# A change to a kernel

A Trainium2 kernel in raw Bass. Each change is traced through the code before it is run; then its result is given, and at the end why.

## The inputs

From the reference program:

~~~python
D_MODEL = 1024
BATCH = 1
SEQ = 512
DEPTH = 2
GRID_W = 64
CTX_LEN = 256
HEAD_DIM = 64
NA_HEADS = 4
NA_WIN_R = 8
NA_WIN_C = 16
ML_HEADS = 4
ML_CONV = 3
ML_CHUNK = 128
MLA_HEADS = 8
MLA_NOPE = 64
MLA_ROPE = 32
MLA_V = 64
Q_LORA = 384
KV_LORA = 256
NA_W = NA_HEADS * HEAD_DIM
ML_W = ML_HEADS * HEAD_DIM
MLA_W = MLA_HEADS * MLA_V
D_MIX = NA_W + ML_W + MLA_W
D_FF = -(-8 * D_MODEL // (3 * 256)) * 256
ROPE_BASE = 10000.0
EPS = 1e-6
Q_BLOCK = 128
NA_SCALE = HEAD_DIM ** -0.5
MLA_SCALE = (MLA_NOPE + MLA_ROPE) ** -0.5
IN_SPLITS = (NA_W, NA_W, NA_W, ML_W, ML_W, ML_W, ML_W, 4 * ML_HEADS, Q_LORA, KV_LORA, MLA_ROPE)
IN_OFFSETS = tuple(sum(IN_SPLITS[:i + 1]) for i in range(len(IN_SPLITS) - 1))
D_IN = sum(IN_SPLITS)
kernel_name = 'hybrid_na_mlstm_mla_dit_block'
_drawn_inputs = setup_inputs
def setup_inputs(seed: int = 0) -> dict:
    key = jax.random.key(seed)
    ks = jax.random.split(key, 24)
    D = D_MODEL
    def nrm(k, shape, s):
        return jax.random.normal(k, shape, jnp.float32) * s
    lin = jnp.linspace(3.0, 6.0, ML_HEADS, dtype=jnp.float32)
    zer = jnp.zeros((ML_HEADS,), jnp.float32)
    gate_base = jnp.concatenate([zer, lin, zer, lin])[None, :]
    return {
        'x': nrm(ks[0], (BATCH, SEQ, D), 1.0),
        'c': nrm(ks[1], (BATCH, D), 1.0),
        'ctx': nrm(ks[2], (BATCH, CTX_LEN, D), 1.0),
        'c_ctx': nrm(ks[3], (D,), 1.0),
        'w_mod': nrm(ks[4], (DEPTH, D, 6 * D), 0.5 * D ** -0.5),
        'b_mod': nrm(ks[5], (DEPTH, 6 * D), 0.02),
        'g_mix': 1.0 + nrm(ks[6], (DEPTH, D), 0.05),
        'g_ffn': 1.0 + nrm(ks[7], (DEPTH, D), 0.05),
        'w_in': nrm(ks[8], (DEPTH, D, D_IN), D ** -0.5),
        'b_gate': gate_base + nrm(ks[9], (DEPTH, 4 * ML_HEADS), 0.1),
        'na_qk_gain': 1.0 + nrm(ks[10], (DEPTH, 2, HEAD_DIM), 0.05),
        'na_rpb': nrm(ks[11], (DEPTH, NA_HEADS, 2 * NA_WIN_R - 1, 2 * NA_WIN_C - 1), 0.2),
        'ml_conv_w': nrm(ks[12], (DEPTH, ML_CONV, 2 * ML_W), ML_CONV ** -0.5),
        'ml_conv_b': nrm(ks[13], (DEPTH, 2 * ML_W), 0.02),
        'ml_head_gain': 1.0 + nrm(ks[14], (DEPTH, ML_HEADS, HEAD_DIM), 0.05),
        'mla_gq': 1.0 + nrm(ks[15], (DEPTH, Q_LORA), 0.05),
        'mla_gkv': 1.0 + nrm(ks[16], (DEPTH, KV_LORA), 0.05),
        'w_uq': nrm(ks[17], (DEPTH, Q_LORA, MLA_HEADS * (MLA_NOPE + MLA_ROPE)), Q_LORA ** -0.5),
        'w_ukv': nrm(ks[18], (DEPTH, KV_LORA, MLA_HEADS * (MLA_NOPE + MLA_V)), KV_LORA ** -0.5),
        'mla_qk_gain': 1.0 + nrm(ks[19], (DEPTH, 2, MLA_NOPE + MLA_ROPE), 0.05),
        'w_out': nrm(ks[20], (DEPTH, D_MIX, D), D_MIX ** -0.5),
        'w_ffn_in': nrm(ks[21], (DEPTH, D, 2 * D_FF), D ** -0.5),
        'w_ffn_out': nrm(ks[22], (DEPTH, D_FF, D), D_FF ** -0.5),
    }
def setup_inputs(seed=0):
    import zlib
    import numpy as np
    out = dict(_drawn_inputs(seed))
    spreads = {}
    factors = {'g_mix': 6.633,
     'na_qk_gain': 8.0,
     'na_rpb': 8.0,
     'ml_conv_b': 36.826,
     'ml_head_gain': 8.0,
     'mla_gq': 8.0,
     'mla_gkv': 8.0,
     'mla_qk_gain': 8.0}
    for name, (base, spread) in spreads.items():
        noise = np.random.default_rng([zlib.crc32(name.encode()), seed]).standard_normal(out[name].shape)
        drawn = base * np.exp(spread * noise) if base else spread * noise
        out[name] = __import__('jax').numpy.asarray(drawn.astype(out[name].dtype))
    for name, factor in factors.items():
        out[name] = (out[name] * factor).astype(out[name].dtype)
    return out
~~~

## The kernel

This version passes the check below. Parts that the changes do not touch are left out, as marked.

~~~python
import concourse.bass as bass
from concourse import mybir
from contextlib import ExitStack
import numpy as np
D_MODEL, SEQ, CTX_LEN, DEPTH = 1024, 512, 256, 2
TOK = CTX_LEN + SEQ
GRID_W, HEAD_DIM = 64, 64
NA_HEADS, NA_WIN_R, NA_WIN_C = 4, 8, 16
ML_HEADS, ML_CHUNK = 4, 128
MLA_HEADS, NOPE, ROPE, V_DIM = 8, 64, 32, 64
QK_DIM = NOPE + ROPE
Q_LORA, KV_LORA = 384, 256
# ... lines 13 to 15 left out
P = 128
KT = D_MODEL // P
# ... lines 18 to 30 left out
UW = 1024
NA_V, NA_QK, NA_OUT = 0, 2, 6
ML_G, ML_QK, ML_O, ML_V, ML_QK1 = 8, 9, 11, 13, 15
MA_CKV, MA_CQ, MA_KR, MA_V, MA_OUT = 17, 19, 22, 25, 30
ML_OUT, MA_HEAD = (23, 26), (24, 27, 28, 29)
# ... lines 36 to 53 left out
RING = 3
RING_AT = 20832
SCOPES = RING_AT + RING * UW + 512
C_GMIX, C_GFFN, C_BMOD = 0, 8, 16
C_NAQ, C_NAK = 64, 66
C_GI, C_GF, C_GM = 67, 68, 69
# ... lines 60 to 67 stand in the diff
    fp32, fp32r, bf16 = mybir.dt.float32, mybir.dt.float32r, mybir.dt.bfloat16
    ALU, ACT, AX = mybir.AluOpType, mybir.ActivationFunctionType, mybir.AxisListType
    es = ExitStack()
    with es:
        def sb(name, shape, dt=fp32, stack=es):
            return stack.enter_context(nc.sbuf_tensor(name, shape, dt))
        def sem(name):
            return es.enter_context(nc.semaphore(name))
        hhi = sb("hhi", [P, KT, TOK], fp32r)
        hlo = sb("hlo", [P, KT, TOK], fp32r)
        whi = sb("whi", [P, 2, UW], fp32r)
        wlo = sb("wlo", [P, 2, UW], fp32r)
        psum = es.enter_context(nc.psum_tensor("psum", [P, 8 * 512], fp32))
        def bank(n):
            return psum[:, 512 * n:512 * n + 512]
# ... lines 83 to 143 left out
        def ma_scope(a):
            d = dict(cqhi=a("cqhi", [P, 3, TOK], fp32r), cqlo=a("cqlo", [P, 3, TOK], fp32r),
                     ckhi=a("ckhi", [P, 2, TOK], fp32r), cklo=a("cklo", [P, 2, TOK], fp32r),
                     sqk=a("masqk", [P, TOK]), sqq=a("masqq", [P, TOK]), kr=a("krraw", [P, TOK]),
# ... lines 148 to 156 left out
        RNG, NRM, NA, ML, MA, FF = (scope(f) for f in (ring_scope, norm_scope, na_scope, ml_scope, ma_scope, ff_scope))
# ... lines 158 to 168 left out
        lc = sb("lc", [P, DEPTH, NCOL])
# ... lines 170 to 182 left out
        xin = [sem(f"xin{k}") for k in range(KT)]
        cin_in, const_in, csil_zero = sem("cond_in"), sem("const_in"), sem("csil_zero")
        cols_in = sem("cols_in")
        rope_in, dirm_read = sem("rope_in"), sem("dirm_read")
        mod0_in = [sem(f"mod0_in{i}") for i in range(MOD_HEAD // 2)]
        ring_in = [sem(f"ring_in{i}") for i in range(RING)]
        small_in, mask_in = sem("small_in"), sem("mask_in")
        raw_full = [sem(f"raw_full{i}") for i in range(RAW)]
        hi_done, lo_done = sem("hi_done"), sem("lo_done")
        w_used = sem("w_used")
        pe_phase, act_phase, dve_phase = sem("pe_phase"), sem("act_phase"), sem("dve_phase")
        act_chain, dve_chain = sem("act_chain"), sem("dve_chain")
        mod_c, mod_row, mod_tr, mod_add = (sem(x) for x in ("mod_halves", "mod_rows", "mod_turned", "mod_added"))
        mod_sums, mod_red = sem("mod_sums"), sem("mod_reduced")
        sq_done, sq_used, st_done = sem("sq_done"), sem("sq_used"), sem("st_done")
        r_done, t_done, h_hi, h_lo = sem("r_done"), sem("t_done"), sem("h_hi"), sem("h_lo")
        s_ps, s_nmx, s_exp, s_rs, s_sc = (sem(x) for x in ("scores", "negmax", "exps", "inv_rowsum", "probs_scaled"))
        t_ps, pt_hi, pt_lo = sem("probsT"), sem("probsT_hi"), sem("probsT_lo")
        pv_ps, o_lo = sem("pv"), sem("o_lo")
        x_free = sem("x_free")
        ff_free = sem("ff_free")
        ff_sa, ff_uf, ff_uhi = sem("ff_silu"), sem("ff_prod"), sem("ff_uhi")
        ev_ps, ev_a = sem("ev_ps"), sem("ev_a")
        out_done = sem("out_done")
        sq2, rs2 = sem("head_squares"), sem("head_rsqrt")
        na_scaled = sem("na_scaled")
        nak_x, nav_x, nav_t, nav_lo = (sem(x) for x in ("na_keys_x", "na_values_out", "na_values_turned", "na_values_lo"))
        bias_ps, bias_ev, o_ps = sem("bias_ps"), sem("bias_ev"), sem("o_ps")
        ml_t, ml_a, ml_d = sem("ml_tensor"), sem("ml_scalar"), sem("ml_vector")
        bank_full = [sem(f"bank_full{i}") for i in range(4)]
        bank_free = [sem(f"bank_free{i}") for i in range(4)]
        k_proj, q_proj, k_sq, q_sq = sem("k_projected"), sem("q_projected"), sem("k_squares"), sem("q_squares")
        k_r, q_r, k_t, q_t = sem("k_rsqrt"), sem("q_rsqrt"), sem("k_scaled"), sem("q_scaled")
        q_read = sem("q_psum_read")
        k_hi, q_hi, k_lo, q_lo = sem("k_hi"), sem("q_hi"), sem("k_lo"), sem("q_lo")
        p_lo, av_x, col_max = sem("p_lo"), sem("values_x"), sem("col_max")
        o_rec, o_mul, o_hi, ma_v = sem("o_inverse"), sem("o_scaled"), sem("o_hi"), sem("v_hi")
        HG = D_FF // P
        def FFU(j):
            at = 0
            for g, n in enumerate(FF_GROUPS):
                if j < at + n:
# ... lines 225 to 230 left out
        def u0(l, off):
            return l * UNITS + off
# ... lines 233 to 372 left out
        K_PS = psum[:, 512 * 4 + 256:512 * 6]
# ... lines 374 to 389 left out
        def _(sp):
# ... lines 391 to 395 left out
            sp.dma_start(lc[:, :, :], cols).then_inc(cols_in, 16)
# ... lines 397 to 412 left out
            for n in range(0, MOD_HEAD, 2):
# ... lines 414 to 416 left out
                for half in range(2):
                    sp.dma_start(NRM["wm0"][:, HEAD_SLOT[c], 4 * half:4 * half + 4, :],
                                 w_mod[0, c, :, 4 * half:4 * half + 4, :]).then_inc(mod0_in[c], 16)
# ... lines 420 to 450 left out
        def _(pool):
            def lo(u, q, first=False):
# ... lines 453 to 455 left out
                for c in range(0, UW, UW // 4):
                    nc.gpsimd.tensor_tensor(wlo[:, q % 2, c:c + UW // 4], raw[:, q % RAW, c:c + UW // 4],
                                            whi[:, q % 2, c:c + UW // 4], ALU.subtract).then_inc(lo_done, 1)
# ... lines 459 to 464 left out
        def _(act):
            A = nc.scalar.activation
            chain, hi_next, nph, smalls = [0], [0], [0], [0]
            def seq(ins):
                chain[0] += 1
                ins.then_inc(act_chain, 1)
                act.wait_ge(act_chain, chain[0])
            def hi(u, q, first=False):
# ... lines 473 to 476 left out
                A(whi[:, q % 2, :], raw[:, q % RAW, :], ACT.Copy).then_inc(hi_done, 1)
# ... lines 478 to 629 left out
            def ml_act(l, full):
# ... lines 631 to 660 left out
                def v_of(i):
                    act.wait_ge(ml_t, T_(l, f"v{i}"))
                    A(va[:, 2 * i:2 * i + 2, :, 0:64],
                      bank((6, 7, 4)[i]).rearrange("p (t h d) -> p t h d", t=2, h=4), ACT.Copy).then_inc(ml_a, 1)
                def keys_of(pr, name, banks):
                    act.wait_ge(ml_t, T_(l, name))
# ... lines 667 to 676 left out
                act.wait_ge(ml_t, T_(l, "tm"))
# ... lines 678 to 685 left out
                act.wait_ge(ml_t, T_(l, "dec"))
                A(ML["dec"][:, :, :], bank(0)[:, 0:24].rearrange("p (x c) -> p x c", x=4), ACT.Copy).then_inc(ml_a, 1)
                def weights(i):
                    h, cs = ml_unit(l, i)
                    for d in range(2):
                        act.wait_ge(ml_t, T_(l, f"e{'ab'[d]}{i}"))
                        if d == 0 and i >= 2:
                            act.wait_ge(ml_t, T_(l, f"i{i - 2}"))
# ... lines 694 to 714 left out
                for i in range(MLU):
# ... lines 716 to 736 left out
                    if i == 7:
                        act.wait_ge(ml_a, A_(l, "raw_q0"))
                        A(MA["kr"][:, q0:], ML["raw"][:, 2, q0:], ACT.Square).then_inc(ml_a, 1)
# ... lines 740 to 744 left out
                act.wait_ge(ml_t, T_(l, "nk"))
# ... lines 746 to 749 left out
                act.wait_ge(ml_t, T_(l, "nq2"))
# ... lines 751 to 761 left out
            def latent_act(l, full):
# ... lines 763 to 765 left out
                rk, rq = MA["r"][:, 0, :], MA["r"][:, 1, :]
# ... lines 767 to 781 left out
                def v_hi(t):
# ... lines 783 to 785 left out
                    A(v_heads(hhi, t, 1), v[:, :, 1, :], ACT.Copy).then_inc(ma_v, 1)
                def k_square(h):
                    act.wait_ge(k_proj, G(h) + 1)
                    A(MA["sqk"][0:64, :], K_PS[0:64, :], ACT.Square).then_inc(k_sq, 1)
# ... lines 790 to 792 left out
                def k_rsqrt(h):
                    if G(h):
                        act.wait_ge(k_lo, G(h))
                    for x, (c0, c1) in enumerate(((CTX_LEN, TOK), (0, CTX_LEN))):
                        src, b = filled("sumk", h, x)
                        A(rk[:, c0:c1], src[:, 0:c1 - c0], ACT.Ln, bias=eps[:, 0:1], scale=1.0 / QK_DIM).then_inc(bank_free[b], 1)
                    act.wait_ge(bank_free[b], RINGS[l, "sumk", h, 1] // 4 + 1)
                    A(rk, rk, ACT.Exp, scale=-0.5).then_inc(k_r, 1)
                def q_rsqrt(h):
                    if G(h):
                        act.wait_ge(q_lo, G(h))
                    for x, cs in enumerate((XQ, CQ) if full else (XQ,)):
                        src, b = filled("sumq", h, x)
                        A(rq[:, cs], src[:, 0:cs.stop - cs.start], ACT.Ln, bias=eps[:, 0:1],
                          scale=1.0 / QK_DIM).then_inc(bank_free[b], 1)
                    act.wait_ge(bank_free[b], RINGS[l, "sumq", h, 1 if full else 0] // 4 + 1)
                    A(rq[:, 0:qw], rq[:, 0:qw], ACT.Exp, scale=-0.5).then_inc(q_r, 1)
                def k_round(h):
                    act.wait_ge(k_t, G(h) + 1)
                    A(MA["khi"][0:96, h % 2, :], rk[0:96, :], ACT.Copy).then_inc(k_hi, 1)
# ... lines 813 to 831 left out
                def o_round(h, x):
                    cs, ts = (XQ, CQ)[x], (slice(CTX_LEN, TOK), slice(0, CTX_LEN))[x]
                    act.wait_ge(o_mul, o_count(l, h, x) + 1)
                    A(hhi[:, h // 2, ts], MA["of"][:, cs], ACT.Copy).then_inc(o_hi, 1)
# ... lines 836 to 947 left out
        def _(pe):
            mm = nc.tensor.matmul
# ... lines 950 to 959 left out
            def unit(u):
                pe.wait_ge(lo_done, 4 * (u + 1))
                return whi[:, u % 2, :], wlo[:, u % 2, :]
            def tiles_of(x):
                return lambda k: x[:, k, :]
            def feature_unit(u, pair, rr, srch=None, srcl=None, m=P, nk=KT, at=0, done=True, tiles=None, last=None):
                srch, srcl = (tiles_of(hhi), tiles_of(hlo)) if srch is None else (srch, srcl)
                wh, wl = whi[:, u % 2, :], wlo[:, u % 2, :]
# ... lines 968 to 1085 left out
            def na_inputs(l, full):
                ua, ub = u0(l, NA_V), u0(l, NA_V) + 1
                for k in range(KT):
# ... lines 1089 to 1093 left out
                    if k % 4 == 0:
                        wh, wl = unit((ua, ub)[k // 4])
                    pe.wait_ge(h_lo, 16 * l + k + 1)
                    c = 256 * (k % 4)
                    for f in range(2):
                        a = slice(c + P * f, c + P * f + P)
                        mm3(bank(f), wh[:, a], wl[:, a], hhi[:, k, CTX_LEN:], hlo[:, k, CTX_LEN:], k == 0, k == KT - 1)
                        ins = mm3(bank(2 + f)[:, 0:CTX_LEN], wh[:, a], wl[:, a], hhi[:, k, 0:CTX_LEN], hlo[:, k, 0:CTX_LEN],
# ... lines 1102 to 1115 left out
                for g in range(16):
# ... lines 1117 to 1132 left out
                    if k == 0:
                        wh, wl = unit(u + j)
                    for r0, r1 in ranges(full or j):
                        ins = mm3(psum_pair(psum, 2 + j)[:, r0:r1], wh[:, P * k:P * k + P], wl[:, P * k:P * k + P],
                                  hhi[:, k, r0:r1], hlo[:, k, r0:r1], k == 0, k == KT - 1)
# ... lines 1138 to 1143 left out
            def na_second(l, full):
                u = u0(l, NA_QK) + 2
                unit(u)
# ... lines 1147 to 1152 left out
                unit(u + 1)
# ... lines 1154 to 1165 left out
            def att_pe(l):
                steps = PLAN[l, 0] + PLAN[l, 1]
                def scores(s, b, kind, t, a, pr):
# ... lines 1169 to 1173 left out
                    for r0, r1, at in rr:
                        for n, (q, k) in enumerate((("qhi", "khi"), ("qhi", "klo"), ("qlo", "khi"))):
                            for x in range(2):
                                half = slice(64 * x, 64 * x + 64)
                                ins = mm(score_bank(s + x)[:, r0:r1], queries(NA[q][half, pr, :], kind, t),
                                         NA[k][half, pr, r0 + at:r1 + at], start=n == 0, stop=n == 2)
# ... lines 1180 to 1187 left out
                def values(part, s, b, kind, t, a, pr):
                    tiles = (0, 1) if kind == "c" else (0, 1) + NA_VX[t]
                    half = len(tiles) // 2
# ... lines 1191 to 1194 left out
                    for k in (range(half), range(half, 2 * half))[part]:
# ... lines 1196 to 1210 left out
            def ml_pe(l, full):
# ... lines 1212 to 1220 left out
                        nmod[0] += 1
                for i, pair in enumerate((0, 1, 3, 0, 1)):
                    u = u0(l, ML_G) + i
                    unit(u)
                    if i >= 3:
# ... lines 1226 to 1242 stand in the diff
                                                  qk[pr][:, 1, P * c:P * c + P], ident)
                    ins.then_inc(ml_t, 1)
                def turn_out(pr, part, dst):
                    for n, c in enumerate(range(CT, TT) if part == "x" else range(CT)):
                        ins = nc.tensor.transpose(dst[:, P * n:P * n + P], ML["kt"][:, c, P * pr:P * pr + P], ident)
                    ins.then_inc(ml_t, 1)
                def exponents(i):
# ... lines 1250 to 1252 left out
                    for d in range(2):
# ... lines 1254 to 1256 left out
                        mm(dst, selr[:, x:x + P], ML["chi"][:, r0:r0 + w], start=True, stop=False)
                        mm(dst, selr[:, x:x + P], ML["clo"][:, r0:r0 + w], start=False, stop=False)
                        mm(dst, identb[:, :], dirmask[:, d, :].unsqueeze(1).broadcast_to([P, len(cs), P]),
                           start=False, stop=True).then_inc(ml_t, 1)
                def products(i):
# ... lines 1262 to 1265 left out
                    for n, c in enumerate(cs):
                        s = slice(P * c, P * c + P)
                        ins = mm(bank(0)[:, P * n:P * n + P], x[lo:lo + 64, 1, s], x[lo:lo + 64, 0, s], start=True, stop=True)
                    ins.then_inc(ml_t, 1)
                def intra(i):
# ... lines 1271 to 1273 left out
                    for d in range(2):
                        for n, c in enumerate(cs):
                            o = 65 * (len(cs) * d + n)
                            ins = mm(bank(4)[:, o:o + 65], e[:, i % 2, d, P * n:P * n + P], va[:, c, h, :], start=True, stop=True)
                    ins.then_inc(ml_t, 1)
                def inter(i):
# ... lines 1280 to 1284 left out
                    for d in range(2):
                        for n, c in enumerate(cs):
                            o, at = 65 * (len(cs) * d + n), CHUNKS[d].index(c)
                            st = ML["st"][lo:lo + 64, pr, at - 1, d, :] if at else ML["zero"][lo:lo + 64, :]
                            ins = mm(bank(1)[:, o:o + 65], qk[pr][lo:lo + 64, 0, P * c:P * c + P], st, start=True, stop=True)
                    ins.then_inc(ml_t, 1)
                def updates(pr, banks):
                    pe.wait_ge(ml_d, D_(l, f"kw{pr}"))
                    for d in range(2):
                        for n in range(TT - 1):
                            c = CHUNKS[d][n]
                            for a in range(2):
                                ins = mm(banks[d][64 * a:64 * a + 64, 65 * n:65 * n + 65], ML["kw"][:, d, c, 64 * a:64 * a + 64],
                                         va[:, c, 2 * pr + a, :], start=True, stop=True)
                    ins.then_inc(ml_t, 1)
                def latent_piece(j, r):
                    u = u0(l, MA_CKV) + j
                    whole = full or j < 2
                    if r[0]:
                        unit(u)
                        pe.wait_ge(ml_a, A_(l, ("raw_k0", "raw_k1", "raw_q0")[j - 1])) if j else pe.wait_ge(ml_d, D_(l, "s1"))
# ... lines 1306 to 1312 stand in the diff
                mods_one()
                pe.wait_ge(ml_a, A_(l, "ck0"))
                pe.wait_ge(ml_a, A_(l, "o1"))
                turn_keys(0, (bank(2), bank(3)))
                pe.wait_ge(ml_d, D_(l, "rows"))
                for c in range(TT):
# ... lines 1319 to 1321 left out
                ins.then_inc(ml_t, 1)
# ... lines 1323 to 1326 left out
                for x in range(4):
                    ins = mm(bank(0)[:, 6 * x:6 * x + 6], ML["sel2"][:, P * x:P * x + P], ML["small"][:, 3, :], start=True, stop=True)
                ins.then_inc(ml_t, 1)
# ... lines 1330 to 1334 left out
                for i in range(MLU):
# ... lines 1336 to 1338 left out
                    if i == 0:
                        unit(u)
# ... lines 1341 to 1354 left out
                    if i == 1:
                        unit(u + 1)
# ... lines 1357 to 1376 left out
                def sums(src, pair, rr, first, last):
                    for r0, r1 in rr:
                        ins = mm(psum_pair(psum, pair)[:, r0:r1], ones, MA[src][:, r0:r1], start=first, stop=last)
                    return ins
                unit(u0(l, MA_CQ) + 2)
# ... lines 1382 to 1384 left out
                sums("sqq", 3, ranges(True), False, True).then_inc(ml_t, 1)
# ... lines 1386 to 1391 left out
                for j in range(3):
                    pe.wait_ge(ml_a, A_(l, f"sqq{j}"))
                    sums(("kr", "sqk", "sqq")[j], 1, ranges(full), j == 0, j == 2).then_inc(ml_t, 1)
                unit(u0(l, MA_KR))
                pe.wait_ge(ml_a, A_(l, "root_k"))
                feature_unit(u0(l, MA_KR), 3, ranges(True))
            def latent_pe(l, full):
# ... lines 1399 to 1412 left out
                def out_tile(m):
                    u = u0(l, ML_OUT[m // 4])
                    wh, wl = unit(u)
                    if m == 0:
                        pe.wait_ge(ml_d, D_(l, "o1c" if full else "o1x"))
                    for x, (r0, r1) in enumerate(ranges(full)):
                        dst, b = fill("out", m, x)
                        for k in range(2):
                            c = 2 * P * (m % 4) + P * k
                            ins = mm3(dst[:, 0:r1 - r0], wh[:, c:c + P], wl[:, c:c + P], ML["o"][:, k, 0, r0:r1],
# ... lines 1423 to 1446 left out
                def values(h, i):
                    s = lat_step(l, h, i)
                    pe.wait_ge(p_lo, s + 1)
                    if i < TT:
                        if i == 0 and o_count(l, h, 0):
                            pe.wait_ge(o_mul, o_count(l, h, 0) - (1 if full and h else 0))
                        mm3(bank(AV_BANK), v_ones(hhi, h, i), v_ones(hlo, h, i), MA["phi"][:, s % 3, :],
                            MA["plo"][:, s % 3, :], i == 0, i == TT - 1).then_inc(av_x, 1)
                    else:
                        dst, b = fill("avc", h)
                        for k in range(CT):
                            cs = slice(CTX_LEN * k, CTX_LEN * k + CTX_LEN)
                            ins = mm3(dst[:, 0:CTX_LEN], v_ones(hhi, h, k), v_ones(hlo, h, k), MA["phi"][:, s % 3, cs],
                                      MA["plo"][:, s % 3, cs], k == 0, k == CT - 1)
                        ins.then_inc(bank_full[b], 1)
                def v_tile(t):
                    wh, wl = unit(u0(l, MA_V))
                    dst, b = fill("v", t)
                    for k in range(2):
                        ts, c = slice(P * t, P * t + P), slice(512 * k, 512 * k + 512)
                        mm(dst, MA["ckhi"][:, k, ts], wh[:, c], start=k == 0, stop=False)
                        mm(dst, MA["cklo"][:, k, ts], wh[:, c], start=False, stop=False)
                        ins = mm(dst, MA["ckhi"][:, k, ts], wl[:, c], start=False, stop=k == 1)
                    ins.then_inc(bank_full[b], 1)
                def k_project(h):
                    wh, wl = unit(u0(l, MA_HEAD[h // 2]))
                    if h == 0:
                        pe.wait_ge(ml_d, D_(l, "latents"))
                    if G(h):
                        pe.wait_ge(k_t, G(h))
                    for r0, r1 in ranges(True):
                        if r0 == 0 and G(h):
                            pe.wait_ge(q_read, G(h))
                        for k in range(2):
                            c = 512 * (h % 2) + 384 + 64 * k
                            ins = mm3(K_PS[0:64, r0:r1], wh[:, c:c + 64], wl[:, c:c + 64],
                                      MA["ckhi"][:, k, r0:r1], MA["cklo"][:, k, r0:r1], k == 0, k == 1)
                    ins.then_inc(k_proj, 1)
                def q_project(h):
                    wh, wl = unit(u0(l, MA_HEAD[h // 2]))
                    if G(h):
                        pe.wait_ge(q_read, G(h))
                    for r0, r1 in ranges(full):
                        cs = XQ if r0 else CQ
                        if r0 == 0:
                            pe.wait_ge(k_sq, G(h) + 1)
                        for k in range(3):
                            c = 512 * (h % 2) + P * k
                            ins = mm3(Q_PS[:, cs], wh[:, c:c + P], wl[:, c:c + P],
                                      MA["cqhi"][:, k, r0:r1], MA["cqlo"][:, k, r0:r1], k == 0, k == 2)
                    ins.then_inc(q_proj, 1)
                    if h % 2:
                        pe.drain().then_inc(w_used, 1)
                def k_sums(h):
                    pe.wait_ge(k_sq, G(h) + 1)
                    for x, (r0, r1) in enumerate(ranges(True)):
                        dst, b = fill("sumk", h, x)
                        mm(dst[:, 0:r1 - r0], ones[0:96, :], MA["sqk"][0:96, r0:r1], start=True, stop=True).then_inc(bank_full[b], 1)
                def q_sums(h):
                    pe.wait_ge(q_sq, G(h) + 1)
                    for x, cs in enumerate((XQ, CQ) if full else (XQ,)):
                        dst, b = fill("sumq", h, x)
                        mm(dst[:, 0:cs.stop - cs.start], ones[0:96, :], MA["sqq"][0:96, cs], start=True, stop=True)\
                            .then_inc(bank_full[b], 1)
                def max_scores(h, t):
                    dst, b = fill("max", h, t)
                    mm(dst, MA["qhi"][0:96, h % 2, P * t:P * t + P], MA["khi"][0:96, h % 2, CTX_LEN:TOK],
                       start=True, stop=True).then_inc(bank_full[b], 1)
                def max_context(h, pair):
# ... lines 1516 to 1519 left out
                    for x in range(2):
                        t = 2 * pair + x
                        ins = mm(dst[:, CTX_LEN * x:CTX_LEN * x + CTX_LEN], MA["qhi"][0:96, h % 2, P * t:P * t + P],
                                 MA["khi"][0:96, h % 2, 0:CTX_LEN], start=True, stop=True)
                    ins.then_inc(bank_full[b], 1)
                def max_row(h, x):
                    dst, b = fill("row", h, x)
                    pe.wait_ge(col_max, (2 * G(h) if full else MLA_HEADS * (DEPTH - 1) + G(h)) + x + 1)
                    for t in range(2 if x else 4):
                        c = 12 + t if x else 8 + t
                        ins = mm(dst[96:97, P * t:P * t + P], MA["mx"][:, c:c + 1], ident, start=True, stop=True)
# ... lines 1531 to 1597 left out
            def ff_in_unit(u, par, ab, full, quarters=False):
                wh, wl = (whi[:, u % 2, :], wlo[:, u % 2, :]) if quarters else unit(u)
# ... lines 1600 to 1605 left out
                for i, (r0, r1) in enumerate(rr):
                    for k in range(KT):
# ... lines 1608 to 1610 left out
                        ins = mm3(dst[:, r0 - q0:r1 - q0], wh[:, c:c + P], wl[:, c:c + P],
                                  hhi[:, k, r0:r1], hlo[:, k, r0:r1], k == 0, k == KT - 1)
                ins.then_inc(w_used, 1)
            def ff_first(l, full):
# ... lines 1615 to 1620 left out
                w = (unit(u), unit(u + 1))
# ... lines 1622 to 1676 left out
        def _(dve):
            V = nc.vector
            chain, nph, taken = [0], [0], [0]
            def seq(ins):
                chain[0] += 1
                ins.then_inc(dve_chain, 1)
                dve.wait_ge(dve_chain, chain[0])
# ... lines 1684 to 1783 left out
            def na_query(l, pr, full):
# ... lines 1785 to 1787 left out
                V.scalar_tensor_tensor(t[:, q0:], psum_pair(psum, 2)[:, q0:], lc[:, l, C_NAQ:C_NAQ + 1],
                                       NA["r"][:, q0:], ALU.mult, ALU.mult).then_inc(na_scaled, 1)
# ... lines 1790 to 1893 left out
            def ml_dve(l, full):
# ... lines 1895 to 1911 left out
                V.tensor_scalar(rows[:, 1, :], psum_pair(psum, 0)[64:100, :], lc[0:36, l, C_GM:C_GM + 1],
                                lc[0:36, l, C_GF:C_GF + 1], ALU.mult, ALU.add).then_inc(ml_d, 1)
                def conv(pr, a, u, pair):
# ... lines 1915 to 1921 left out
                    seq(V.drain())
# ... lines 1923 to 1965 left out
                def states(pr, banks):
                    dve.wait_ge(ml_t, T_(l, f"u{pr}"))
                    for n in range(TT - 1):
                        for d in range(2):
                            u, c = banks[d][:, 65 * n:65 * n + 65], CHUNKS[d][n]
                            x = 2 * d + pr
                            if n:
                                ins = V.scalar_tensor_tensor(st[:, pr, n, d, :], st[:, pr, n - 1, d, :],
                                                             ML["dec"][:, x, c:c + 1], u, ALU.mult, ALU.add)
                            else:
                                ins = V.tensor_copy(st[:, pr, 0, d, :], u)
                        if n < TT - 2:
                            seq(ins)
                    ins.then_inc(ml_d, 1)
                def weigh(i):
# ... lines 1981 to 1983 left out
                    dve.wait_ge(ml_t, T_(l, f"p{i}"))
                    V.scalar_tensor_tensor(e[:, i % 2, :, 0:w], bank(0)[:, 0:w].unsqueeze(1).broadcast_to([P, 2, w]),
                                           HEAD_DIM ** -0.5, e[:, i % 2, :, 0:w], ALU.mult, ALU.mult).then_inc(ml_d, 1)
                def join(i):
# ... lines 1988 to 1990 left out
                    dve.wait_ge(ml_t, T_(l, f"x{i}"))
                    for d in range(2):
                        ins = V.tensor_tensor(hs[:, d, :, :], bank(1)[:, 65 * n * d:65 * n * d + 65 * n].rearrange("p (c n) -> p c n", c=n),
                                              tm[:, k0:k0 + n, 1, 32 * d + h:32 * d + h + 1].broadcast_to([P, n, 65]), ALU.mult)
# ... lines 1995 to 1998 left out
                def normalize(h):
                    dve.wait_ge(ml_d, D_(l, f"ad{2 * h + 1}"))
                    x, dn = hin[:, h % 2, :, c0:, :], den[:, :, c0:]
                    seq(V.scalar_tensor_tensor(dn, x[:, :, :, 64], -1.0, x[:, :, :, 64], ALU.mult, ALU.max))
                    for d in range(2):
                        ins = V.tensor_tensor(dn[:, d, :], dn[:, d, :], tm[:, c0:, 2, 32 * d + h], ALU.max)
                    seq(ins)
                    seq(V.reciprocal(dn, dn))
                    seq(V.tensor_tensor(x[:, :, :, 0:64], x[:, :, :, 0:64],
                                        dn.unsqueeze(3).broadcast_to([P, 2, TT - c0, 64]), ALU.mult))
# ... lines 2009 to 2014 left out
                def scale_head(h):
                    dve.wait_ge(ml_a, A_(l, f"rs{h}"))
                    V.tensor_tensor(kt[:, c0:, 64 * h:64 * h + 64], ML["hsum"][:, h % 2, c0:, :],
                                    ML["ssq"][:, c0:].unsqueeze(2).broadcast_to([P, TT - c0, 64]), ALU.mult).then_inc(ml_d, 1)
                def gate(pr, part, src):
                    dve.wait_ge(ml_t, T_(l, f"ht{pr}{part}"))
                    cs = slice(CTX_LEN, TOK) if part == "x" else slice(0, CTX_LEN)
                    of, o = ML["of"][:, cs], ML["o"]
                    seq(V.scalar_tensor_tensor(of, src[:, 0:cs.stop - cs.start], lc[:, l, C_HG + pr:C_HG + pr + 1],
                                               ML["osig"][:, pr, cs], ALU.mult, ALU.mult))
# ... lines 2025 to 2057 left out
                def scaled(j):
# ... lines 2059 to 2061 left out
                    V.scalar_tensor_tensor(src[:, p0:], src[:, p0:], lc[:, l, col:col + 1], MA["r"][:, n, p0:],
                                           ALU.mult, ALU.mult).then_inc(ml_d, 1)
# ... lines 2064 to 2072 left out
            def rotate(x):
                V.tensor_tensor(MA["rt"][64:96, :], x[96:128, :], tab[96:128, :], ALU.mult)
                seq(V.tensor_tensor(x[64:96, :], x[64:96, :], tab[64:96, :], ALU.mult))
                return V.tensor_tensor(x[64:96, :], x[64:96, :], MA["rt"][64:96, :], ALU.add)
            def latent_dve(l, full):
# ... lines 2078 to 2080 left out
                rk, rq, mx = MA["r"][:, 0, :], MA["r"][:, 1, :], MA["mx"]
# ... lines 2082 to 2085 left out
                def probs_lo(h, i):
# ... lines 2087 to 2092 left out
                    if not rounds_twice(i):
                        seq(V.tensor_copy(MA["phi"][:, s % 3, :], MA["p"][:, s % 2, :]))
                    V.tensor_tensor(MA["plo"][:, s % 3, :], MA["p"][:, s % 2, :], MA["phi"][:, s % 3, :],
                                    ALU.subtract).then_inc(p_lo, 1)
                def v_lo(t):
                    at = RINGS[l, "v", t]
                    dve.wait_ge(ma_v, TT * l + t + 1)
                    v = bank(RING_BANKS[at % 4]).rearrange("p (j a n) -> p j a n", j=MLA_HEADS // 2, a=2)
                    V.tensor_tensor(v_heads(hlo, t, 0), v[:, :, 0, :], v_heads(hhi, t, 0), ALU.subtract)
# ... lines 2102 to 2109 stand in the diff
                                           ALU.mult, ALU.mult).then_inc(q_read, 1)
                    dve.wait_ge(q_read, G(h) + 1)
                    rotate(rq[:, XQ]).then_inc(q_t, 1)
                def k_rest(h):
                    dve.wait_ge(k_hi, G(h) + 1)
                    V.tensor_tensor(MA["klo"][0:96, h % 2, :], rk[0:96, :], MA["khi"][0:96, h % 2, :], ALU.subtract).then_inc(k_lo, 1)
# ... lines 2116 to 2131 left out
                def o_scale(h, x):
# ... lines 2133 to 2138 left out
                    if x == 0:
                        V.tensor_tensor(MA["of"][ro, cs], bank(AV_BANK)[ro, :], MA["rec"][ro, cs], ALU.mult).then_inc(o_mul, 1)
                    else:
                        at = RINGS[l, "avc", h]
                        seq(V.tensor_tensor(MA["of"][ro, cs], bank(RING_BANKS[at % 4])[ro, 0:CTX_LEN], MA["rec"][ro, cs], ALU.mult))
                        V.drain().then_inc(bank_free[at % 4], 1)
                        V.drain().then_inc(o_mul, 1)
                def o_rest(h, x):
                    cs, ts = (XQ, CQ)[x], (slice(CTX_LEN, TOK), slice(0, CTX_LEN))[x]
                    dve.wait_ge(o_hi, o_pairs(l, h, x) + 1)
                    V.tensor_tensor(hlo[:, h // 2, ts], MA["of"][:, cs], hhi[:, h // 2, ts], ALU.subtract)
                def out_add(m):
                    for x, (r0, r1) in enumerate(ranges(full)):
                        src, b = filled("out", m, x)
                        V.scalar_tensor_tensor(xres[:, m, r0:r1], src[:, 0:r1 - r0], mods[:, l, 16 + m, cls(r0):cls(r0) + 1],
                                               xres[:, m, r0:r1], ALU.mult, ALU.add).then_inc(bank_free[b], 1)
                def rope_key():
                    dve.wait_ge(ml_a, A_(l, "kk"))
# ... lines 2157 to 2163 stand in the diff
                    rope_key()
                    q_scale(0)
                    k_scale(0)
                    v_lo(0)
                    v_lo(1)
# ... lines 2169 to 2228 left out
            def mod_product(n):
# ... lines 2230 to 2232 left out
                for half in range(2):
                    h = 2 * (e - MOD_HEAD) + half
                    dve.wait_ge(ring_in[h % RING], 16 * (h // RING + 1))
                    for j in range(4):
                        if half or j:
                            dve.wait_ge(mod_sums, 8 * n + 4 * half + j)
                        for c in range(2):
                            acc, k = FF["macc"][:, n % 2, c, :], 4 * half + j
                            w, x = RNG["wm"][:, h % RING, j, :], csil[:, k, c:c + 1]
                            if k:
                                ins = V.scalar_tensor_tensor(acc, w, x, acc, ALU.mult, ALU.add)
                            else:
                                ins = V.tensor_scalar(acc, w, x, None, ALU.mult)
                        ins.then_inc(mod_sums, 1)
                    V.drain().then_inc(mod_c, 1)
            def ff_dve(l, full):
                q0 = 0 if full else CTX_LEN
                j0 = 0
                for g, n in enumerate(FF_GROUPS):
                    b, bo = u0(l, FF_IN[g]), u0(l, FF_OUT[g])
                    gj, gx = l * HG + j0, l * XPL + (2 + g) * KT
                    for j in range(j0, j0 + n):
                        uf, hi_, lo_ = FF["uf"][:, j % 2, q0:], FF["uhi"][:, j - j0, q0:], FF["ulo"][:, j - j0, q0:]
                        dve.wait_ge(ff_sa, l * HG + j + 1)
                        V.tensor_tensor(uf, FF["sa"][:, j % 2, q0:], ff_psum(j % 2, 1, full), ALU.mult).then_inc(ff_uf, 1)
# ... lines 2258 to 2265 left out
                    for m in range(KT):
                        dve.wait_ge(w_used, bo + m + 1)
                        for r0, r1 in ranges(full):
                            ins = V.scalar_tensor_tensor(xres[:, m, r0:r1], psum_pair(psum, m % 2)[:, r0:r1],
                                                         mods[:, l, 40 + m, cls(r0):cls(r0) + 1],
                                                         xres[:, m, r0:r1], ALU.mult, ALU.add)
# ... lines 2272 to 2288 left out
            def constants():
# ... lines 2290 to 2292 left out
                seq(V.tensor_scalar(lc[:, :, C_NAQ:C_NAQ + 2], lc[:, :, C_NAQ:C_NAQ + 2],
                                    HEAD_DIM ** -0.5, None, ALU.mult))
            for l in range(DEPTH):
                full = l < DEPTH - 1
                norm_phase(l, 0, True)
                seq(V.drain())
# ... lines 2299 to 2312 left out
                seq(V.drain())
                ff_dve(l, full)
                barrier()
def weight_units(w_in, w_uq, w_ukv, w_out, w_ffn_in, w_ffn_out):
# ... lines 2317 to 2324 left out
    for l in range(DEPTH):
# ... lines 2326 to 2330 left out
        for half in range(2):
            put(NA_V + half, wi[:, 4 * half:4 * half + 4, o_v:o_v + na])
            put(ML_V + half, wi[:, 4 * half:4 * half + 4, o_ml + 2 * ml:o_ml + 3 * ml])
# ... lines 2334 to 2349 left out
        r[:, :, NOPE:QK_DIM] = wi[:, :, o_kr:o_kr + ROPE]
        r[:, :, QK_DIM:QK_DIM + h2] = wi[:, :, o_kr + h2:o_kr + ROPE]
        r[:, :, QK_DIM + h2:] = wi[:, :, o_kr:o_kr + h2]
        put(MA_KR, r)
        uq = rows(w_uq[l]).reshape(P, Q_LORA // P, MLA_HEADS, QK_DIM)
        uq = np.concatenate([uq, uq[..., NOPE + h2:], uq[..., NOPE:NOPE + h2]], axis=-1)
        ukv = rows(w_ukv[l]).reshape(P, KV_LORA // P, MLA_HEADS, NOPE + V_DIM)
        put(MA_V, ukv[..., NOPE:])
        for j in range(MLA_HEADS // 2):
            put(MA_HEAD[j], uq[:, :, 2 * j], ukv[:, :, 2 * j, :NOPE], uq[:, :, 2 * j + 1], ukv[:, :, 2 * j + 1, :NOPE])
# ... lines 2360 to 2375 left out
def columns(g_mix, g_ffn, b_mod, na_qk_gain, b_gate, ml_conv_w, ml_conv_b, ml_head_gain, mla_gq, mla_gkv, mla_qk_gain):
    c = np.zeros((P, DEPTH, NCOL), np.float32)
    tiles = lambda v: v.reshape(-1, P).T
    for l in range(DEPTH):
# ... lines 2380 to 2391 left out
                c[:, l, C_CONV + 4 * i + j] = ml_conv_w[l, j, P * i:P * i + P]
            c[:, l, C_CONV + 4 * i + 3] = ml_conv_b[l, P * i:P * i + P]
        c[:, l, C_HG:C_HG + 2] = tiles(ml_head_gain[l].reshape(-1))
        c[:, l, C_CQ:C_CQ + 3] = tiles(mla_gq[l])
        c[:, l, C_CKV:C_CKV + 2] = tiles(mla_gkv[l])
        for n, col in ((0, C_MQ), (1, C_MK)):
# ... lines 2398 to 2403 stand in the diff
    f[:, 0:P] = np.eye(P)
    f[:, P:2 * P] = 1.0
    for a in range(2):
        f[64 * a:64 * a + 64, 2 * P + 64 * a:2 * P + 64 * a + 64] = 1.0
    for i in range(4):
        for j in range(NDC):
# ... lines 2410 to 2437 left out
def arrays_of(x, c, ctx, c_ctx, w_mod, b_mod, g_mix, g_ffn, w_in, b_gate, na_qk_gain, na_rpb, ml_conv_w, ml_conv_b,
              ml_head_gain, mla_gq, mla_gkv, w_uq, w_ukv, mla_qk_gain, w_out, w_ffn_in, w_ffn_out):
# ... lines 2440 to 2445 left out
    return {
# ... lines 2447 to 2450 left out
        "cols": columns(*(n(a) for a in (g_mix, g_ffn, b_mod, na_qk_gain, b_gate, ml_conv_w, ml_conv_b, ml_head_gain,
                                         mla_gq, mla_gkv, mla_qk_gain))),
# ... lines 2453 to 2466 left out
~~~

## The check

Each version is built for the chip and then run in the instruction-level simulator with its race detector on. The run must end, and the outputs must be finite and agree with the reference within bounds. A version can fail by a data race, a semaphore race, a deadlock, NaN or inf, wrong values, a read of memory that it has not written, or a refusal by the build. The simulator fills memory that was never written with NaN and refuses most reads of bytes that still belong to an earlier tile.

## Change 1, to the kernel above

~~~diff
--- before.py
+++ after.py
@@ -60,8 +60,8 @@
 C_CONV = 70
 C_HG = 86
 C_CQ, C_CKV = 88, 91
-C_MQ, C_MK = 93, 94
-NCOL = 95
+C_MQ, C_MK, C_MKS = 93, 94, 95
+NCOL = 96
 def psum_pair(ps, n):
     return ps[:, 1024 * n + 256:1024 * n + 1024]
 def build(nc, x_t, c_t, w_mod, w_stream, cols, rpb, c_f32, c_rope, c_gate, c_dir, out):
@@ -1226,17 +1226,20 @@
                         pe.wait_ge(ml_d, D_(l, ("gates", "cv0")[i - 3]))
                     feature_unit(u, pair, ranges(full or i < 3))
                     mods_one()
-                (ah, al), (bh, bl) = unit(u0(l, ML_V)), unit(u0(l, ML_V) + 1)
+                uv = u0(l, ML_V)
+                def v_part(t, half):
+                    dst = bank((6, 7, 4)[t // 2])[:, 256 * (t % 2):256 * (t % 2) + 256]
+                    wh, wl = whi[:, (uv + half) % 2, :], wlo[:, (uv + half) % 2, :]
+                    for k in range(4 * half, 4 * half + 4):
+                        c = 256 * (k % 4)
+                        mm(dst, hhi[:, k, P * t:P * t + P], wh[:, c:c + 256], start=k == 0, stop=False)
+                        mm(dst, hlo[:, k, P * t:P * t + P], wh[:, c:c + 256], start=False, stop=False)
+                        ins = mm(dst, hhi[:, k, P * t:P * t + P], wl[:, c:c + 256], start=False, stop=k == KT - 1)
+                    return ins
                 def v_tiles(b):
-                    for t in (2 * b, 2 * b + 1):
-                        dst = bank((6, 7, 4)[b])[:, 256 * (t % 2):256 * (t % 2) + 256]
-                        for k in range(KT):
-                            wh, wl = (ah, al) if k < 4 else (bh, bl)
-                            c = 256 * (k % 4)
-                            mm(dst, hhi[:, k, P * t:P * t + P], wh[:, c:c + 256], start=k == 0, stop=False)
-                            mm(dst, hlo[:, k, P * t:P * t + P], wh[:, c:c + 256], start=False, stop=False)
-                            ins = mm(dst, hhi[:, k, P * t:P * t + P], wl[:, c:c + 256], start=False, stop=k == KT - 1)
-                    ins.then_inc(ml_t, 1)
+                    v_part(2 * b, 1)
+                    v_part(2 * b + 1, 0)
+                    v_part(2 * b + 1, 1).then_inc(ml_t, 1)
                 def turn_keys(pr, banks):
                     for c in range(TT):
                         ins = nc.tensor.transpose(banks[c // 4][:, P * (c % 4):P * (c % 4) + P],
@@ -1306,7 +1309,12 @@
                         feature_unit(u, 3, [r], done=not whole)
                     elif whole:
                         feature_unit(u, 3, [r])
+                unit(uv)
+                v_part(4, 0)
                 pe.wait_ge(ml_d, D_(l, "ck0"))
+                v_part(0, 0)
+                v_part(2, 0)
+                unit(uv + 1)
                 v_tiles(0)
                 mods_one()
                 v_tiles(1)
@@ -2102,8 +2110,8 @@
                     V.tensor_tensor(v_heads(hlo, t, 1), v[:, :, 1, :], v_heads(hhi, t, 1), ALU.subtract).then_inc(bank_free[at % 4], 1)
                 def k_scale(h):
                     dve.wait_ge(k_r, G(h) + 1)
-                    V.scalar_tensor_tensor(rk[0:64, :], K_PS[0:64, :], lc[0:64, l, C_MK:C_MK + 1], rk[0:64, :], ALU.mult, ALU.mult)
-                    V.tensor_tensor(rk[64:96, :], MA["kr"][64:96, :], rk[64:96, :], ALU.mult).then_inc(k_t, 1)
+                    V.scalar_tensor_tensor(rk[0:96, :], K_PS[0:96, :], lc[0:96, l, C_MKS:C_MKS + 1], rk[0:96, :],
+                                           ALU.mult, ALU.mult).then_inc(k_t, 1)
                 def q_scale(h):
                     dve.wait_ge(q_r, G(h) + 1)
                     V.scalar_tensor_tensor(rq[:, 0:qw], Q_PS[:, 0:qw], lc[:, l, C_MQ:C_MQ + 1], rq[:, 0:qw],
@@ -2157,7 +2165,7 @@
                     x = ML["raw2"][:, 1, :]
                     seq(V.tensor_scalar(x[64:128, :], x[64:128, :], lc[64:128, l, C_MK:C_MK + 1], None, ALU.mult))
                     seq(rotate(x[:, CTX_LEN:TOK]))
-                    V.tensor_copy(MA["kr"][64:96, :], x[64:96, :])
+                    seq(V.tensor_copy(K_PS[64:96, :], x[64:96, :]))
                 def lead_in():
                     for m in range(4):
                         out_add(m)
@@ -2398,6 +2406,7 @@
             g = mla_qk_gain[l, n]
             h2 = ROPE // 2
             c[:, l, col] = np.concatenate([g, g[NOPE + h2:], g[NOPE:NOPE + h2]])
+        c[0:NOPE, l, C_MKS], c[NOPE:QK_DIM, l, C_MKS] = mla_qk_gain[l, 1, 0:NOPE], 1.0
     return c
 def tables():
     f = np.zeros((P, MASKS_AT + 256 * NA_X), np.float32)
~~~

### Trace

1. Hunks in diff order.
 - Columns: C_MKS = 95, NCOL 95 to 96; `lc` grows by 2*4 = 8 bytes per partition.
 - `ml_pe`: V weight units uv, uv+1 are no longer both taken up front; `v_part(t, half)` is split out; banks 6, 7, 4.
 - Call site: `unit(uv)` and `v_part(4, 0)` come before the `ck0` wait; `v_part(0, 0)`, `v_part(2, 0)` and `unit(uv + 1)` after it.
 - `k_scale`: one instruction over K_PS rows 0:96 instead of two.
 - `rope_key`: the rotated key goes to `K_PS[64:96, :]` instead of `MA["kr"][64:96, :]`, inside `seq`.
 - `columns`: fills C_MKS.

2. Column. `c[0:NOPE, l, C_MKS], c[NOPE:QK_DIM, l, C_MKS] = mla_qk_gain[l, 1, 0:NOPE], 1.0` sets rows 0:64 to the key gain and 64:96 to 1. It sits in the `for l` body, after the n loop, so both layers are filled. Old rows 64:96 were kr*rk; the new form is K_PS*1.0*rk, the same value. `lc` is loaded whole by `sp.dma_start(lc[:, :, :], cols)`, and `columns` allocates with NCOL. The arithmetic agrees.

3. V weights. uv = l*UNITS + 13 and uv+1 use opposite parities of `whi`. `unit(uv)` waits lo_done for 4*(uv+1) before the first half-0 read, `unit(uv + 1)` before the first half-1 read. `v_tiles(0)` reads half 0 again in `v_part(1, 0)`. The old code read both slots through `v_tiles(2)`, so the release lies no earlier than that call, which is itself left out; the new final use is in the same call. The slots hold.

4. V accumulation. Does a start wipe an open partial sum? t=0 opens bank 6 columns 0:256, t=2 bank 7, t=4 bank 4. `v_tiles(0)` finishes t=0 with k=4..7, then t=1 starts in bank 6 columns 256:512. The PSUM page of the Trainium skill says a first_mm clears bits of the whole bank on its quadrants, not data. By then t=0 needs no more adds. `v_tiles(1)`: t=2 closes, then t=3. `v_tiles(2)`: t=4 closes, then t=5. At most one group is open per bank.

5. Bank 4 held open from `v_part(4, 0)` to `v_tiles(2)`. Printed work between: banks 6 and 7, `turn_keys(0, (bank(2), bank(3)))`. The transposes at 1319 to 1321 and the bank of `mods_one` are left out, so a start there in bank 4 cannot be excluded or shown. Before `ck0`, the preceding feature units use pairs 0, 1, 3, 0, 1, that is banks 0 to 3, 6 and 7. The `ck0` wait protects pair 3, and banks 6 and 7 are still written only after it. No fault is visible here.

6. `k_scale` operands. in0 is PSUM rows 0:96, in1 is SBUF `rk`, the scalar is SBUF; all start at partition 0. One PSUM tensor, fp32. The copy into K_PS is fp32 too, from partition 64 to partition 64, so the four-byte write rule is kept.

7. Do rows 64:96 of K_PS survive eight heads? `K_PS = psum[:, 512 * 4 + 256:512 * 6]`: bank 4 columns 256:512 (context) and bank 5. `k_project` writes only `K_PS[0:64, r0:r1]`, quadrants 0 and 1. `seq` orders the copy before the first `k_scale` on the same engine. A start of another group in bank 4 clears bits and leaves data. The value survives if nobody else writes those columns.

8. Who else touches banks 4 and 5 in quadrant 2? `Q_PS` is defined in left-out lines. `q_project` waits `k_sq` only at `r0 == 0`, and `k_project` waits `q_read` only at `r0 == 0`: exactly the waits needed if the context part of Q shares a bank with the context part of K. With XQ 512 wide and CQ 256 wide, that places Q_PS at bank 3 plus the low half of bank 4, ending where K_PS begins. This placement is inferred. The output `Q_PS[:, cs]` has 128 rows, so it writes quadrant 2 of bank 4, at columns disjoint from K's.

9. Is the copy ordered with that write at head 0 of layer 0? DVE: `lead_in` runs `out_add(0..3)`, then `rope_key`, which waits `ml_a` for "kk", computes, and copies to K_PS[64:96, 0:768], bank 4 included. PE: `q_project(0)` at l=0 has G(0)=0, so `if G(h)` skips the `q_read` wait; the x range goes first, then at r0=0 it waits `k_sq` >= 1. That count comes from `k_square(0)` on ACT, after `k_proj` = 1, after the "latents" signal from `ml_dve`. None of these follows `rope_key`. So PE waits for nothing the copy posts.

10. Does DVE wait for `q_project(0)` instead? `rope_key` has only "kk", and the preceding out_adds wait for bank_full of out tiles 0 to 3. `q_scale(0)`, whose `q_r` wait would imply the Q product is done, comes after the copy. The sole escape is an out tile issued after `q_project(0)` on PE, since matmuls complete in order. The PE call order is left out. The indications favour out tiles first: unit 23 (ML_OUT[0]) precedes unit 24 (MA_HEAD[0]), and `lead_in` takes out_adds before everything else. In that order the copy and the context Q matmuls are both freed after out tile 3 with nothing between them.

11. Was this hazard there before? The old destination was SBUF `MA["kr"]`, so DVE had no PSUM write here. Old reads of K_PS in `k_scale(0)` came after `k_r`, hence after the sums. The new write comes earlier than that protection. The PSUM page says two engines on one bank and quadrant at once raise a collision, even at disjoint columns.

12. Other heads. `k_scale(h)` reads quadrant 2 as well now; `q_project(h+1)` follows `k_project(h+1)`, which waits `k_t`, so it is ordered. Layer 1 has no CQ part, and its copy comes after "kk". ACT's `k_square(0)` reads rows 0:64 only, other quadrants, which the page allows together.

13. Weighing. Arithmetic, operands and V groups appear sound. The riskiest access is the copy into K_PS[64:96, 0:256] against the context half of `q_project(0)` in layer 0; no printed wait on either side orders them, and only a hidden PE order could. The forecast is a PSUM bank race, with a pass the main alternative if the out tiles follow `q_project(0)`.

Verdict before the run: it fails with a data race (chance of passing: 42 in 100).

### Result

The version failed with a data race.

~~~text
PsumBankConflict: PSUM bank conflict (core 0): PE WRITE(psum) and the earlier DVE WRITE(psum) both use PSUM bank 4, partitions 64-95, and nothing orders them: the earlier instruction is DVE instruction #430 and engine PE is only synchronized with DVE instructions through #421.
Prior Instruction I-16606 : DVE TensorCopy wait:S[dve_chain]>=88 out=[dt.float32@psum_set+264448:[[4096, 32], [1, 768]]] in=[dt.float32@maraw2_set+99072:[[1536, 32], [1, 768]]]  update:S[dve_chain]++1
Current Instruction I-6063 :  PE Matmult wait:S[k_squares]>=1 out=[dt.float32@psum_set+2048:[[4096, 128], [1, 256]]] in=[dt.float32r@cqhi_set:[[2304, 128], [1, 256]], dt.float32r@whi_set:[[2048, 128], [1, 128]]] start_tensor_calc=True stop_tensor_calc=False tile_size=(128, 128) tile_position=(0, 0) 
~~~

## Trying a fix

Step 9 found this. Its copy is I-16606, DVE #430, from K_PS[64:96]; I-6063, holding only k_squares>=1, writes offset 2048, confirming the bank 4 low half inferred in step 8. PE knows DVE through #421. The context Q product must wait for the copy's completion.

~~~diff
--- before.py
+++ after.py
@@ -214,5 +214,5 @@
         k_proj, q_proj, k_sq, q_sq = sem("k_projected"), sem("q_projected"), sem("k_squares"), sem("q_squares")
         k_r, q_r, k_t, q_t = sem("k_rsqrt"), sem("q_rsqrt"), sem("k_scaled"), sem("q_scaled")
-        q_read = sem("q_psum_read")
+        q_read, kr_ps = sem("q_psum_read"), sem("key_rope_psum")
         k_hi, q_hi, k_lo, q_lo = sem("k_hi"), sem("q_hi"), sem("k_lo"), sem("q_lo")
         p_lo, av_x, col_max = sem("p_lo"), sem("values_x"), sem("col_max")
@@ -1498,4 +1498,5 @@
                         cs = XQ if r0 else CQ
                         if r0 == 0:
+                            pe.wait_ge(kr_ps, l + 1)
                             pe.wait_ge(k_sq, G(h) + 1)
                         for k in range(3):
@@ -2166,5 +2167,6 @@
                     seq(V.tensor_scalar(x[64:128, :], x[64:128, :], lc[64:128, l, C_MK:C_MK + 1], None, ALU.mult))
                     seq(rotate(x[:, CTX_LEN:TOK]))
-                    seq(V.tensor_copy(K_PS[64:96, :], x[64:96, :]))
+                    V.tensor_copy(K_PS[64:96, :], x[64:96, :]).then_inc(kr_ps, 1)
+                    dve.wait_ge(kr_ps, l + 1)
                 def lead_in():
                     for m in range(4):
~~~

The copy posts kr_ps itself, so the wait before the context Q product orders the two bank 4 writes, and the DVE wait still orders the copy before k_scale. The copy ran before I-6063 in the failing run, so it needs nothing later on PE and no deadlock should follow. One copy per layer gives count l + 1. The remaining risk is a later conflict in hidden uses of banks 4 and 5, especially in layer 1. Chance of passing: 84 in 100.

The patched version passed the check.

The pass confirms that waiting for the copy before the context Q product removes the reported race, without deadlock. Layer 1 has no context Q product, so only layer 0 makes that wait. The patched version was not run on a chip. One phrase of the try needs correcting: the copy I-16606 does not read from `K_PS[64:96, :]`; it reads `ML["raw2"]` and writes `K_PS[64:96, :]`. It cures the fault, since the copy itself posts `kr_ps`. It holds that product, and the PE work queued behind it, until the copy is done; at later heads of layer 0 the count is already reached. No other printed place needs mending. No run tested the V hunks alone.

## Why change 1 failed

The deciding rule, in the PSUM page of the Trainium skill and in the check, goes by bank and 32-partition quadrant, so disjoint columns give no protection. Before the change the rotated key went to SBUF, and the vector reads of `K_PS` came in `k_scale(0)`, after `q_scale(0)` and its `q_r` wait, which likely follows the Q product.

A chip would be harmed whenever the two overlap in time: the page reports status 1004 and mostly dropped VectorE writes, at disjoint columns too. That overlap was not run.

The trace in hindsight. Step 9 decided it, and step 10 looked for an order from the other side.

Step 8 inferred the place of `Q_PS`, which is defined in unprinted lines; the message confirms the context part and does not show the x part. Step 10 guessed the PE call order from unit numbers; the result settles that no order came from it in either direction. Step 5 left the banks used by `mods_one` and the omitted transposes open; the patched version keeps those V hunks and passed, so the check found no fault there.

Step 11 credits `k_r` for the old reads; `lead_in` also puts `q_scale(0)` before `k_scale(0)`, and its `q_r` wait is the one tied to the Q sums.

To carry over. When a vector result moves from SBUF into spare PSUM partitions, list every access of another engine, reads included, to the same bank and 32-partition quadrant, disjoint columns included. Find for each the waits, direct or through a third engine, that order it with the new access on every trip, also the first, where guards such as `if G(h)` are skipped.
